# A change to a kernel

A Trainium2 kernel in Tile for eight cores. Each change is traced through the code before it is run; then its result is given, and at the end why.

## The inputs

From the reference program:

~~~python
D_MODEL = 1024
BATCH = 1
SEQ = 512
DEPTH = 1
MIX_WIDTH = D_MODEL
ATT_WIDTH = MIX_WIDTH // 2
ATT_HEAD_DIM = 64
ATT_HEADS = ATT_WIDTH // ATT_HEAD_DIM
ROT_DIM = ATT_HEAD_DIM // 4
ROPE_THETA = 500000.0
MOBA_BLOCK = 256
MOBA_TOPK = 3
Q_CHUNK = 128
MLSTM_WIDTH = MIX_WIDTH - ATT_WIDTH
MLSTM_HEADS = 4
MLSTM_HEAD_DIM = MLSTM_WIDTH // MLSTM_HEADS
MLSTM_CHUNK = 64
CONV_WIDTH = 4
NORM_EPS = 1e-6
IN_SPLITS = (ATT_WIDTH,) * 4 + (MLSTM_WIDTH,) * 5 + (MLSTM_HEADS,) * 2
kernel_name = 'hybrid_moba_mlstm_block'
_drawn_inputs = setup_float32
def setup_float32(seed: int = 0) -> dict:
    key = jax.random.key(0)
    ks = jax.random.split(key, 12)
    f32 = jnp.float32
    nrm = lambda k, shape: jax.random.normal(k, shape, f32)
    in_cols = sum(IN_SPLITS)
    return {
        'x': nrm(ks[0], (BATCH, SEQ, D_MODEL)),
        'pre_norm_g': 1.0 + 0.05 * nrm(ks[1], (DEPTH, D_MODEL)),
        'w_in': nrm(ks[2], (DEPTH, D_MODEL, in_cols)) * D_MODEL ** -0.5,
        'mlstm_i_bias': 0.1 * nrm(ks[3], (DEPTH, MLSTM_HEADS)),
        'mlstm_f_bias': jnp.linspace(3.0, 6.0, MLSTM_HEADS, dtype=f32)[None, :] + 0.01 * nrm(ks[4], (DEPTH, MLSTM_HEADS)),
        'conv_w': nrm(ks[5], (DEPTH, CONV_WIDTH, 2 * MLSTM_WIDTH)) * CONV_WIDTH ** -0.5,
        'conv_b': 0.01 * nrm(ks[6], (DEPTH, 2 * MLSTM_WIDTH)),
        'attn_out_g': 1.0 + 0.05 * nrm(ks[7], (DEPTH, ATT_WIDTH)),
        'mlstm_out_g': 1.0 + 0.05 * nrm(ks[8], (DEPTH, MLSTM_WIDTH)),
        'w_out': nrm(ks[9], (DEPTH, MIX_WIDTH, D_MODEL)) * MIX_WIDTH ** -0.5,
        'post_norm_g': 1.0 + 0.05 * nrm(ks[10], (DEPTH, D_MODEL)),
    }
def setup_float32(seed=0):
    import zlib
    import numpy as np
    out = dict(_drawn_inputs(seed))
    spreads = {}
    factors = {'mlstm_i_bias': 200.0, 'conv_b': 8.0, 'mlstm_out_g': 12.237, 'attn_out_g': 3.435}
    for name, (base, spread) in spreads.items():
        noise = np.random.default_rng([zlib.crc32(name.encode()), seed]).standard_normal(out[name].shape)
        drawn = base * np.exp(spread * noise) if base else spread * noise
        out[name] = jnp.asarray(drawn.astype(out[name].dtype))
    for name, factor in factors.items():
        out[name] = (out[name] * factor).astype(out[name].dtype)
    return out
def setup_inputs():
    return {k: jnp.asarray(v).astype(jnp.bfloat16) for k, v in setup_float32(0).items()}
~~~

## The kernel

This version passes the check below.

~~~python
import numpy as np
import concourse.bass as bass
from concourse.replica_groups import get_cc_xor_peer_info
from concourse import mybir
F32 = mybir.dt.float32
BF = mybir.dt.bfloat16
A = mybir.AluOpType
AF = mybir.ActivationFunctionType
X = mybir.AxisListType.X
EPS = 1e-6
BIG = 1e30
def input_shard_spec():
    return {}
def _rope_tables():
    import ml_dtypes
    half = 8
    inv = np.power(np.float32(500000.0), -np.arange(half, dtype=np.float32) * np.float32(2.0 / 16))
    ang = np.arange(512, dtype=np.float32)[:, None] * inv[None, :]
    cos, sin = np.cos(ang).T, np.sin(ang).T
    c = np.ones((128, 512), np.float32)
    s = np.zeros((128, 512), np.float32)
    r = np.zeros((128, 128), np.float32)
    for h in range(2):
        o = 64 * h
        c[o : o + 8] = cos
        c[o + 8 : o + 16] = cos
        s[o : o + 8] = sin
        s[o + 8 : o + 16] = sin
        for i in range(8):
            r[o + 8 + i, o + i] = -1.0
            r[o + i, o + 8 + i] = 1.0
    return np.concatenate([c, s, r], axis=1).astype(ml_dtypes.bfloat16)
def _sum_table():
    import ml_dtypes
    p, m = np.arange(128)[:, None], np.arange(128)[None, :]
    return (p % 64 == m % 64).astype(ml_dtypes.bfloat16)
def kernel(tc, ins, outs):
    with tc.manual_schedule():
        _body(tc, ins, outs)
def _body(tc, ins, outs):
    nc = tc.nc
    x = ins["x"][0]
    w_in = ins["w_in"][0]
    w_out = ins["w_out"][0]
    out = outs[0][0]
    g = nc.gpsimd
    V = nc.vector
    S = nc.scalar
    T = nc.tensor
    from contextlib import ExitStack
    with ExitStack() as es:
        P = es.enter_context(tc.sbuf_pool(name="main", bufs=1))
        PS = es.enter_context(tc.psum_pool(name="psum", bufs=1))
        def sb(shape, dt, name):
            return P.tile(shape, dt, name=name)
        def bank(i, shape, dt=F32):
            return PS.tile(shape, dt, name=f"b{i}")
        xt = sb([128, 4, 1024], BF, "xt")
        xv = x.rearrange("(t p) d -> p t d", p=128)
        wt = sb([128, 8, 642], BF, "wt")
        wv = w_in.rearrange("(k p) c -> p k c", p=128)
        rope = sb([128, 1152], BF, "rope")
        ropeD = nc.inline_tensor(_rope_tables(), name="rope_tab")
        wo = sb([128, 8, 1024], BF, "wo")
        prg = sb([8, 128], BF, "prg")
        prm = sb([12, 128], BF, "prm")
        pbias = sb([128, 2], BF, "pbias")
        pfg = sb([128, 8], F32, "pfg")
        pf = sb([128, 12], F32, "pf")
        gB = sb([128, 512], BF, "gB")
        xres = sb([128, 512], BF, "xres")
        nc.sync.dma_start(out=xt[:, 0, :], in_=xv[:, 0, :])
        nc.sync.dma_start(out=xt[:, 1, :], in_=xv[:, 1, :])
        nc.sync.dma_start(out=prg[:], in_=ins["pre_norm_g"][0].rearrange("(k p) -> k p", p=128))
        for t in range(2, 4):
            nc.sync.dma_start(out=xt[:, t, :], in_=xv[:, t, :])
        warm = sb([128, 512], BF, "warm")
        V.memset(warm[:], 0.0)
        onet = sb([128, 1], F32, "onet")
        epst = sb([128, 1], F32, "epst")
        tmp1 = sb([128, 1], F32, "tmp1")
        V.memset(onet[:], 1.0)
        V.memset(epst[:], EPS)
        S.activation(tmp1[:], onet[:], AF.Sqrt)
        idf = sb([128, 128], F32, "idf")
        idb = sb([128, 128], BF, "idb")
        onesf = sb([128, 128], F32, "onesf")
        g.memset(idf[:], 0.0)
        g.affine_select(out=idf[:], in_=idf[:], compare_op=A.not_equal, fill=1.0, base=0, pattern=[[-1, 128]], channel_multiplier=1)
        V.tensor_copy(idb[:], idf[:])
        g.memset(onesf[:], 1.0)
        pid = nc.partition_id()
        j4 = pid % 4
        base = pid * 128 + (pid // 4) * 1536
        def ldw(gi, pos):
            nc.sync.dma_start(out=wt[:, :, pos * 128 : pos * 128 + 128], in_=wv[:, :, bass.ds(base + 512 * gi, 128)])
        ldw(2, 4)
        with nc.allow_non_contiguous_dma(reason="gate columns"):
            nc.sync.dma_start(out=wt[:, :, 640:641], in_=wv[:, :, bass.ds(4608 + j4, 1)])
            nc.sync.dma_start(out=wt[:, :, 641:642], in_=wv[:, :, bass.ds(4612 + j4, 1)])
        ldw(1, 1)
        ldw(0, 0)
        nc.sync.dma_start(out=rope[:], in_=ropeD[:, :])
        ldw(3, 2)
        nc.sync.dma_start(out=wt[:, :, 384:512], in_=wv[:, :, bass.ds(j4 * 128 + 4096, 128)])
        row = lambda ap, n: ap.rearrange("(o p) -> o p", o=n)
        c4 = bass.ds(j4 * 128, 128)
        cw = ins["conv_w"][0].rearrange("j (w c) -> (j w) c", w=2)
        g.dma_start(out=prm[2:10, :], in_=cw[:, c4])
        g.dma_start(out=prm[10:12, :], in_=row(ins["conv_b"][0], 2)[:, c4])
        with nc.allow_non_contiguous_dma(reason="small params"):
            g.dma_start(out=pbias[:, 0:1], in_=ins["mlstm_i_bias"][0, bass.ds(j4, 1)].partition_broadcast(128))
            g.dma_start(out=pbias[:, 1:2], in_=ins["mlstm_f_bias"][0, bass.ds(j4, 1)].partition_broadcast(128))
        g.dma_start(out=prm[0:1, :], in_=row(ins["attn_out_g"][0, c4], 1))
        g.dma_start(out=prm[1:2, :], in_=row(ins["mlstm_out_g"][0, c4], 1))
        wov = w_out.rearrange("(k p) c -> p k c", p=128)
        for q in range(4):
            nc.sync.dma_start(out=wo[:, 2 * q : 2 * q + 2, :], in_=wov[:, 2 * q : 2 * q + 2, :])
        for h in range(2):
            nc.sync.dma_start(out=gB[64 * h : 64 * h + 64, :], in_=ins["post_norm_g"][0, 512 * h : 512 * h + 512].partition_broadcast(64))
            nc.sync.dma_start(out=xres[64 * h : 64 * h + 64, :], in_=x[bass.ds(pid * 64, 64), 512 * h : 512 * h + 512])
        L = sb([128, 128], F32, "L")
        send = sb([128, 8, 130], BF, "send")
        recv = sb([128, 8, 130], BF, "recv")
        Lb = sb([128, 128], BF, "Lb")
        sumD = nc.inline_tensor(_sum_table(), name="sum_tab")
        nc.sync.dma_start(out=Lb[:], in_=sumD[:, :])
        def dummies(wp, n):
            for _ in range(n):
                T.matmul(wp[:], warm[:, 0:128], warm[:], start=True, stop=True)
        hT = sb([128, 8, 512], BF, "hT")
        ssA = sb([128, 4], F32, "ssA")
        ssB = sb([128, 4], F32, "ssB")
        lnv = sb([128, 4], F32, "lnv")
        rstd = sb([128, 4], F32, "rstd")
        dgx = sb([128, 4, 128], BF, "dgx")
        junk = sb([128, 512], BF, "junk")
        junk2 = sb([128, 512], BF, "junk2")
        pgp = bank(4, [128, 8], BF)
        wp7 = bank(5, [128, 512])
        dummies(wp7, 6)
        T.transpose(pgp[:], prg[:], idb[0:8, 0:8])
        def stats(t):
            c = slice(t, t + 1)
            S.activation(junk[:], xt[:, t, 0:512], AF.Square, accum_out=ssA[:, c])
            V.tensor_tensor_reduce(junk2[:], xt[:, t, 512:1024], xt[:, t, 512:1024], 1.0 / 1024, EPS, A.mult, A.add, ssB[:, c])
        def root(t):
            c = slice(t, t + 1)
            S.activation(lnv[:, c], ssA[:, c], AF.Sqrt, scale=1.0 / 1024, bias=ssB[:, c])
        def scale(t):
            c = slice(t, t + 1)
            V.reciprocal(rstd[:, c], lnv[:, c])
            V.tensor_scalar(dgx[:, t, :], idb[:], rstd[:, c], None, A.mult)
        def transp(t, tp):
            for k in range(8):
                T.matmul(tp[k // 2][:, k % 2, (t % 2) * 128 : (t % 2) * 128 + 128], xt[:, t, k * 128 : k * 128 + 128], dgx[:, t, :], start=True, stop=True)
        def evac(hf, tp):
            def one(k, eng):
                o = hT[:, k, 256 * hf : 256 * hf + 256]
                i = tp[k // 2][:, k % 2, :]
                if eng is S:
                    S.activation(o, i, AF.Copy, scale=pfg[:, k : k + 1])
                else:
                    eng.tensor_scalar(o, i, pfg[:, k : k + 1], None, A.mult)
            def pair(q, eng):
                o = hT[:, 2 * q : 2 * q + 2, 256 * hf : 256 * hf + 256]
                eng.tensor_tensor(o, tp[q][:], pfg[:, 2 * q : 2 * q + 2].unsqueeze(2).to_broadcast([128, 2, 256]), A.mult)
            one(0, S)
            pair(1, V)
            one(1, S)
            one(4, S)
            pair(3, V)
            one(5, S)
        def projv(vp, hf, nv):
            for t2 in range(2):
                t = 2 * hf + t2
                for k in range(8):
                    T.matmul(vp[:, t2, 0:nv], hT[:, k, t * 128 : t * 128 + 128], wt[:, k, 512 : 512 + nv], start=k == 0, stop=k == 7)
        tp0 = [bank(q, [128, 2, 256]) for q in range(4)]
        stats(0)
        root(0)
        stats(1)
        scale(0)
        root(1)
        transp(0, tp0)
        dummies(wp7, 2)
        stats(2)
        scale(1)
        root(2)
        transp(1, tp0)
        dummies(wp7, 1)
        V.tensor_copy(pfg[:], pgp[:])
        stats(3)
        scale(2)
        root(3)
        scale(3)
        evac(0, tp0)
        tp1 = [bank(4 + q, [128, 2, 256]) for q in range(4)]
        transp(2, tp1)
        transp(3, tp1)
        evac(1, tp1)
        def params(i):
            pfp = bank(i, [128, 12], BF)
            T.transpose(pfp[:], prm[:], idb[0:12, 0:12])
            V.tensor_copy(pf[:], pfp[:])
        korder = (0, 2, 3, 1, 4, 6, 7, 5)
        def proj_T(ps, c0, lo=0, hi=8):
            for n in range(lo, hi):
                k = korder[n]
                T.matmul(ps, wt[:, k, c0 : c0 + 128], hT[:, k, :], start=n == 0, stop=n == 7)
        def attn_arm():
            with tc.sbuf_pool(name="attn", bufs=1) as ap:
                N = lambda shape, dt, name: ap.tile(shape, dt, name=name)
                msk = N([128, 512], F32, "msk")
                g.memset(msk[:], 0.0)
                g.affine_select(out=msk[:, 384:512], in_=msk[:, 384:512], compare_op=A.is_ge, fill=-BIG, base=0, pattern=[[-1, 128]], channel_multiplier=1)
                gh = N([128, 1], F32, "gh")
                g.memset(send[:, :, 128:130], 0.0)
                vS = N([128, 4, 2, 65], BF, "vS")
                g.memset(vS[:, :, :, 64:65], 1.0)
                S.activation(tmp1[:], onet[:], AF.Tanh)
                qb = [N([128, 512], BF, f"qb{w}") for w in range(2)]
                t1 = [N([128, 512], BF, f"t1{w}") for w in range(2)]
                t2 = [N([128, 512], BF, f"t2{w}") for w in range(2)]
                kr = N([128, 512], BF, "kr")
                qh = [N([128, 512], BF, f"qh{h}") for h in range(2)]
                for h in range(2):
                    g.memset(qh[h][64 * (1 - h) : 64 * (1 - h) + 64, :], 0.0)
                vp = bank(0, [128, 4, 128])
                def vproj(lo, hi):
                    for m in range(lo, hi):
                        t, k = m // 8, m % 8
                        T.matmul(vp[:, t, :], hT[:, k, t * 128 : t * 128 + 128], wt[:, k, 512:640], start=k == 0, stop=k == 7)
                vproj(0, 16)
                params(6)
                g.tensor_scalar(gh[:], pf[:, 0:1], 0.5, None, A.mult)
                kps = bank(1, [128, 512])
                proj_T(kps[:], 128)
                S.activation(qb[0][:], kps[:], AF.Copy)
                qps = bank(2, [128, 512])
                proj_T(qps[:], 0, 0, 4)
                rk = bank(3, [128, 512])
                T.matmul(rk[:], rope[:, 1024:1152], qb[0][:], start=True, stop=True)
                proj_T(qps[:], 0, 4, 8)
                S.activation(qb[1][:], qps[:], AF.Copy, scale=0.125)
                V.tensor_tensor(t1[0][:], qb[0][:], rope[:, 0:512], A.mult)
                V.tensor_tensor(t2[0][:], rk[:], rope[:, 512:1024], A.mult)
                V.tensor_tensor(kr[:], t1[0][:], t2[0][:], A.add)
                vproj(16, 26)
                rq = bank(5, [128, 512])
                T.matmul(rq[:], rope[:, 1024:1152], qb[1][:], start=True, stop=True)
                vproj(26, 32)
                V.tensor_tensor(t1[1][:], qb[1][:], rope[:, 0:512], A.mult)
                V.tensor_tensor(t2[1][:], rq[:], rope[:, 512:1024], A.mult)
                for h in range(2):
                    sl = slice(64 * h, 64 * h + 64)
                    V.tensor_tensor(qh[h][sl, :], t1[1][sl, :], t2[1][sl, :], A.add)
                S.activation(vS[:, :, :, 0:64], vp[:].rearrange("p t (h d) -> p t h d", h=2), AF.Copy)
                thz, thm, azc = (N([128, 512], F32, n) for n in ("thz", "thm", "azc"))
                mzc = N([128, 256], F32, "mzc")
                gz = N([128, 512], F32, "gz")
                nm, rl = (N([128, 4, 2], F32, n) for n in ("nm", "rl"))
                O = N([128, 4, 128], BF, "O")
                ssq = N([128, 4], F32, "ssq")
                oj = N([128, 128], F32, "oj")
                order = [(i, h) for i in (3, 2, 1, 0) for h in range(2)]
                ps_, pTs, ops, tps = {}, {}, {}, {}
                sv = send[:].rearrange("p (t h) f -> p t h f", h=2)
                g.memset(send[:, :, 128:130], 0.0)
                sms = {}
                def score(n):
                    i, h = order[n]
                    w = 128 * (i + 1)
                    sps = bank(1 + n % 2, [128, 512])
                    T.matmul(sps[:, 0:w], qh[h][:, i * 128 : i * 128 + 128], kr[:, 0:w], start=True, stop=True)
                    sms[n] = sps
                def top(n):
                    i, h = order[n]
                    w = 128 * (i + 1)
                    sm = N([128, 512], F32, f"sm{n % 3}")
                    V.tensor_tensor_reduce(sm[:, 0:w], sms[n][:, 0:w], msk[:, 512 - w : 512], -1.0, 3.0e38, A.add, A.min, nm[:, i, h : h + 1])
                    sms[n] = sm
                def ex(n):
                    i, h = order[n]
                    w = 128 * (i + 1)
                    p = N([128, 512], BF, f"p{n % 3}")
                    S.activation(p[:, 0:w], sms[n][:, 0:w], AF.Exp, scale=-1.0, bias=nm[:, i, h : h + 1])
                    ps_[n] = p
                def trans(n):
                    i, h = order[n]
                    ptp = bank((3, 6)[n % 2], [128, 4, 128], BF)
                    for jb in range(i + 1):
                        T.transpose(ptp[:, jb, :], ps_[n][:, jb * 128 : jb * 128 + 128], idb[:])
                    pTs[n] = ptp
                def ev(n, eng):
                    i, h = order[n]
                    pT = N([128, 4, 128], BF, f"pT{n % 3}")
                    if eng is S:
                        S.activation(pT[:, 0 : i + 1, :], pTs[n][:, 0 : i + 1, :], AF.Copy)
                    else:
                        V.tensor_copy(pT[:, 0 : i + 1, :], pTs[n][:, 0 : i + 1, :])
                    pTs[n] = pT
                def pv(n):
                    i, h = order[n]
                    if h == 0:
                        ops[i] = bank((5, 0)[i % 2], [128, 130])
                    for jb in range(i + 1):
                        T.matmul(ops[i][:, 65 * h : 65 * h + 65], pTs[n][:, jb, :], vS[:, jb, h, :], start=jb == 0, stop=jb == i)
                def rec(i):
                    V.reciprocal(rl[:, i, :].unsqueeze(2), ops[i][:].rearrange("p (h d) -> p h d", h=2)[:, :, 64:65])
                def mul(i):
                    ov = ops[i][:].rearrange("p (h d) -> p h d", h=2)
                    V.tensor_tensor(
                        O[:, i, :].rearrange("p (h d) -> p h d", h=2), ov[:, :, 0:64], rl[:, i, :].unsqueeze(2).to_broadcast([128, 2, 64]), A.mult
                    )
                def sqr(i):
                    S.activation(oj[:], O[:, i, :], AF.Square, accum_out=ssq[:, i : i + 1])
                def ssend():
                    for hh in range(2):
                        sl = slice(64 * hh, 64 * hh + 64)
                        S.activation(sv[sl, :, hh, 128:129], ssq[sl, :].unsqueeze(2), AF.Copy)
                def transO(i):
                    if i % 2:
                        tps[i // 2] = bank((1, 7)[i // 2], [128, 256], BF)
                    T.transpose(tps[i // 2][:, (i % 2) * 128 : (i % 2) * 128 + 128], O[:, i, :], idb[:])
                def finish(b):
                    V.tensor_tensor(
                        send[:, 4 * b : 4 * b + 4, 0:64],
                        tps[b][:].rearrange("p (d t) -> p d t", d=4),
                        gz[:, 256 * b : 256 * b + 256].rearrange("p (d t) -> p d t", d=4),
                        A.mult,
                    )
                azp = bank(7, [128, 512])
                mzp = bank(4, [128, 512])
                one2 = N([128, 1], F32, "one2")
                g.memset(one2[:], 1.0)
                th1z, th1m = N([128, 512], F32, "th1z"), N([128, 256], F32, "th1m")
                mz = lambda lo: proj_T(mzp[:], 384, lo, lo + 2)
                dumb = lambda n, w: [T.matmul(dmy[:, 0:w], warm[:, 0:128], warm[:, 0:w], start=True, stop=True) for _ in range(n)]
                proj_T(azp[:], 256, 0, 4)
                score(0)
                top(0)
                ex(0)
                score(1)
                top(1)
                ex(1)
                proj_T(azp[:], 256, 4, 8)
                score(2)
                top(2)
                ex(2)
                score(3)
                top(3)
                ex(3)
                trans(0)
                ev(0, V)
                mz(0)
                score(4)
                top(4)
                ex(4)
                trans(1)
                ev(1, V)
                score(5)
                top(5)
                S.activation(thz[:], azp[:], AF.Tanh, scale=0.5)
                g.tensor_scalar(th1z[:], thz[:], 1.0, gh[:, 0:1], A.add, A.mult)
                ex(5)
                S.activation(azc[:], azp[:], AF.Copy)
                g.tensor_tensor(gz[:], th1z[:], azc[:], A.mult)
                pv(0)
                mz(2)
                trans(2)
                ev(2, V)
                pv(1)
                rec(3)
                score(6)
                top(6)
                ex(6)
                mul(3)
                trans(3)
                ev(3, V)
                mz(4)
                score(7)
                top(7)
                ex(7)
                trans(4)
                ev(4, V)
                pv(2)
                pv(3)
                rec(2)
                trans(5)
                ev(5, V)
                mul(2)
                mz(6)
                S.activation(thm[:], mzp[:], AF.Tanh, scale=0.5)
                g.tensor_scalar(th1m[:], thm[:, 0:256], 1.0, one2[:, 0:1], A.add, A.mult)
                transO(3)
                trans(6)
                ev(6, V)
                pv(4)
                pv(5)
                rec(1)
                trans(7)
                ev(7, V)
                S.activation(mzc[:], mzp[:, 0:256], AF.Copy)
                g.tensor_tensor(send[:, 0:4, 64:128], th1m[:].rearrange("p (d t) -> p d t", d=4), mzc[:].rearrange("p (d t) -> p d t", d=4), A.mult)
                g.tensor_copy(L[:], Lb[:])
                sqr(3)
                mul(1)
                transO(2)
                pv(6)
                pv(7)
                rec(0)
                finish(1)
                mul(0)
                sqr(2)
                sqr(1)
                dmy = bank(2, [128, 512])
                dumb(1, 256)
                transO(1)
                dumb(1, 256)
                transO(0)
                sqr(0)
                ssend()
                V.scalar_tensor_tensor(
                    send[:, 4:8, 64:128],
                    thm[:, 256:512].rearrange("p (d t) -> p d t", d=4),
                    1.0,
                    mzp[:, 256:512].rearrange("p (d t) -> p d t", d=4),
                    A.add,
                    A.mult,
                )
                finish(0)
                dumb(8, 512)
        def mlstm_arm():
            with tc.sbuf_pool(name="ml", bufs=1) as ap:
                N = lambda shape, dt, name: ap.tile(shape, dt, name=name)
                U = N([128, 128], F32, "U")
                tri = N([128, 128], F32, "tri")
                zero = N([128, 1], F32, "zero")
                bias2 = N([128, 2], F32, "bias2")
                vS = N([128, 4, 129], BF, "vS")
                onesb = N([128, 512], BF, "onesb")
                ub, dg = {}, {}
                for pos in (1, 0):
                    ub[pos] = N([128, 515], BF, f"ub{pos}")
                    dg[pos] = N([128, 5, 128], BF, f"dg{pos}")
                gh = N([128, 1], F32, "gh")
                g.tensor_copy(bias2[:], pbias[:])
                g.affine_select(out=U[:], in_=onesf[:], compare_op=A.is_ge, fill=0.0, base=0, pattern=[[1, 128]], channel_multiplier=-1)
                g.memset(zero[:], 0.0)
                g.memset(ub[1][:, 0:3], 0.0)
                g.memset(ub[0][:, 0:3], 0.0)
                g.memset(onesb[:], 1.0)
                g.memset(vS[:, :, 128:129], 1.0)
                g.memset(send[:, :, 64:130], 0.0)
                def taps(pos):
                    g.tensor_tensor(
                        dg[pos][:], idf[:].unsqueeze(1).to_broadcast([128, 5, 128]), pf[:, 2 + pos : 12 : 2].unsqueeze(2).to_broadcast([128, 5, 128]), A.mult
                    )
                gp = N([128, 2, 4], F32, "gp")
                sp = N([128, 4], F32, "sp")
                vraw = N([128, 4, 128], F32, "vraw")
                vsum = N([128, 4], F32, "vsum")
                nvm = N([128, 4], F32, "nvm")
                S.activation(tmp1[:], onet[:], AF.Softplus)
                vps = [bank(b, [128, 2, 130]) for b in range(2)]
                projv(vps[0], 0, 130)
                params(3)
                taps(1)
                g.memset(tri[:], BIG)
                g.affine_select(out=tri[:], in_=tri[:], compare_op=A.is_gt, fill=0.0, base=0, pattern=[[-1, 128]], channel_multiplier=1)
                taps(0)
                g.tensor_scalar(gh[:], pf[:, 1:2], 0.25, None, A.mult)
                projv(vps[1], 1, 130)
                for b in range(2):
                    V.tensor_tensor(
                        gp[:, :, 2 * b : 2 * b + 2], vps[b][:, :, 128:130].rearrange("p t w -> p w t"), bias2[:].unsqueeze(2).to_broadcast([128, 2, 2]), A.add
                    )
                S.activation(sp[:], gp[:, 1, :], AF.Softplus, scale=-1.0)
                S.activation(tmp1[:], onet[:], AF.Tanh)
                kps = bank(4, [128, 512])
                cum = N([128, 4], F32, "cum")
                V.tensor_tensor_scan(cum[:, 0:3], onesf[:, 0:3], sp[:, 0:3], 0.0, A.mult, A.add)
                for k in range(8):
                    if k == 4:
                        sm = bank(6, [128, 16])
                        T.matmul(sm[:, 0:4], U[:], sp[:], start=True, stop=False)
                        T.matmul(sm[:, 1:4], onesf[:], cum[:, 0:3], start=False, stop=True)
                    proj_T(kps[:], 128, k, k + 1)
                acol, Bc = N([128, 4], F32, "acol"), N([128, 4], F32, "Bc")
                V.tensor_tensor(acol[:], gp[:, 0, :], sm[:, 0:4], A.add)
                V.tensor_copy(Bc[:], sm[:, 0:4])
                for t in range(4):
                    S.activation(vraw[:, t, :], vps[t // 2][:, t % 2, 0:128], AF.Copy, accum_out=vsum[:, t : t + 1])
                g.tensor_scalar(nvm[:], vsum[:], -1.0 / 128, None, A.mult)
                g.tensor_tensor(vS[:, :, 0:128], vraw[:], nvm[:].unsqueeze(2).to_broadcast([128, 4, 128]), A.add)
                S.activation(ub[1][:, 3:515], kps[:], AF.Copy)
                aB = bank(7, [128, 512])
                for t in range(4):
                    T.matmul(aB[:, t * 128 : t * 128 + 128], acol[:, t : t + 1].to_broadcast([128, 128]), idf[:], start=True, stop=True)
                qps = bank(2, [128, 512])
                proj_T(qps[:], 0)
                Mr = N([128, 512], F32, "Mr")
                V.tensor_tensor_scan(Mr[:], aB[:], zero[:, 0:1].to_broadcast([128, 512]), 0.0, A.max, A.max)
                th, r, cps = {}, {}, {}
                for pos in (1, 0):
                    th[pos] = N([128, 512], F32, f"th{pos}")
                    r[pos] = N([128, 512], BF, f"r{pos}")
                def conv(ps, pos, lo, hi):
                    T.matmul(ps, dg[pos][:, 4, :], onesb[:, lo:hi], start=True, stop=False)
                    for jj in range(4):
                        T.matmul(ps, dg[pos][:, jj, :], ub[pos][:, jj + lo : jj + hi], start=False, stop=jj == 3)
                MD = N([128, 4, 128], F32, "MD")
                Mi = N([128, 4, 128], F32, "Mi")
                mc = N([128, 4], F32, "mc")
                g.tensor_tensor(Mi[:], Mr[:].rearrange("p (j t) -> p j t", j=4), idf[:].unsqueeze(1).to_broadcast([128, 4, 128]), A.mult)
                E = N([128, 4, 640], F32, "E")
                mt, em = N([128, 4], F32, "mt"), N([128, 4], F32, "em")
                def off(j):
                    S.activation(E[:, j, 128 : 512 - 128 * j], Mr[:, (j + 1) * 128 :], AF.Exp, scale=-1.0, bias=acol[:, j : j + 1])
                off(0)
                for j in range(4):
                    V.scalar_tensor_tensor(MD[:, j, :], Mr[:, j * 128 : j * 128 + 128], acol[:, j : j + 1], tri[:], A.subtract, A.add)
                V.reduce_sum(mc[:], Mi[:], axis=X)
                V.tensor_tensor(mt[:], Bc[:], mc[:], A.subtract)
                cps1 = bank(5, [128, 512])
                conv(cps1[:], 1, 0, 512)
                S.activation(ub[0][:, 3:515], qps[:], AF.Copy)
                S.activation(E[:, :, 0:128], MD[:], AF.Exp, scale=-1.0)
                cq = [bank(3, [128, 256]), bank(0, [128, 256])]
                for b in range(2):
                    conv(cq[b][:], 0, 256 * b, 256 * b + 256)
                S.activation(th[1][:], cps1[:], AF.Tanh, scale=0.5)
                off(1)
                for b in range(2):
                    sl = slice(256 * b, 256 * b + 256)
                    S.activation(th[0][:, sl], cq[b][:], AF.Tanh, scale=0.5)
                V.scalar_tensor_tensor(r[1][:], th[1][:], 1.0, cps1[:], A.add, A.mult)
                for b in range(2):
                    sl = slice(256 * b, 256 * b + 256)
                    V.scalar_tensor_tensor(r[0][:, sl], th[0][:, sl], 1.0, cq[b][:], A.add, A.mult)
                off(2)
                S.activation(em[:], mt[:], AF.Exp, scale=2.0)
                g.tensor_scalar(em[:], em[:], 1.0e36, EPS, A.min, A.mult)
                ogp = bank(4, [128, 512])
                proj_T(ogp[:], 256, 0, 4)
                tho, G = N([128, 512], F32, "tho"), N([128, 512], F32, "G")
                kS, qS = r[1], r[0]
                wS = []
                sbk = [bank(b, [128, 512]) for b in (5, 2, 7, 3)]
                def sc(j, lo, hi):
                    lo = max(lo, 128 * j)
                    T.matmul(sbk[j][:, lo - 128 * j : hi - 128 * j], kS[:, j * 128 : j * 128 + 128], qS[:, lo:hi], start=True, stop=True)
                sc(0, 0, 256)
                sc(1, 0, 256)
                for j in range(4):
                    sc(j, 256, 512)
                w = [N([128, 512 - 128 * j], BF, f"w{j}") for j in range(4)]
                def weigh(j, lo, hi):
                    V.scalar_tensor_tensor(w[j][:, lo:hi], sbk[j][:, lo:hi], 0.25 * 128 ** -0.5, E[:, j, lo:hi], A.mult, A.mult)
                weigh(0, 0, 256)
                weigh(0, 256, 512)
                weigh(1, 0, 384)
                weigh(2, 0, 256)
                weigh(3, 0, 128)
                wS = w
                nps = [bank(b, [128, 130]) for b in (0, 1, 6, 5)]
                nq, d2, vr, c = (N([128, 4], F32, n) for n in ("nq", "d2", "vr", "c"))
                nj = N([128, 128], F32, "nj")
                st = N([128, 3, 6], F32, "st")
                mv = N([128, 4, 2], F32, "mv")
                proj_T(ogp[:], 256, 4, 7)
                def num(t):
                    for j in range(t + 1):
                        T.matmul(nps[t][:, 0:129], wS[j][:, (t - j) * 128 : (t - j) * 128 + 128], vS[:, j, :], start=j == 0, stop=j == t)
                def stat(t):
                    S.activation(nq[:, t : t + 1], nps[t][:, 128:129], AF.Copy)
                    S.activation(nj[:], nps[t][:, 0:128], AF.Square, scale=128.0 ** -0.5, accum_out=mv[:, t, 1:2])
                num(0)
                stat(0)
                proj_T(ogp[:], 256, 7, 8)
                S.activation(tho[:], ogp[:], AF.Tanh, scale=0.5)
                g.tensor_scalar(G[:], tho[:], 1.0, gh[:, 0:1], A.add, A.mult)
                g.tensor_copy(L[:], Lb[:])
                S.activation(tmp1[:], onet[:], AF.Sqrt)
                num(1)
                num(2)
                num(3)
                wp0 = bank(2, [128, 512])
                dummies(wp0, 5)
                for t in (1, 2):
                    V.bn_stats(st[:, t - 1, :], nps[t][:, 0:128])
                    V.tensor_copy(nq[:, t : t + 1], nps[t][:, 128:129])
                V.tensor_copy(nq[:, 3:4], nps[3][:, 128:129])
                V.bn_stats(st[:, 2, :], nps[3][:, 0:128])
                V.scalar_tensor_tensor(d2[:], nq[:], EPS, nq[:], A.mult, A.mult)
                V.bn_aggr(mv[:, 1, :], st[:, 0, :])
                V.bn_aggr(mv[:, 2, :], st[:, 1, :])
                V.tensor_tensor(d2[:], d2[:], em[:], A.max)
                V.bn_aggr(mv[:, 3, :], st[:, 2, :])
                V.tensor_tensor(vr[:], mv[:, :, 1], d2[:], A.add)
                S.activation(c[:], vr[:], AF.Sqrt)
                V.reciprocal(c[:], c[:])
                hm = N([128, 4, 128], BF, "hm")
                tps = [bank(b, [128, 256], BF) for b in (3, 7)]
                for t in range(4):
                    if t % 2 == 0:
                        S.activation(hm[:, t, :], nps[t][:, 0:128], AF.Copy, scale=c[:, t : t + 1])
                    else:
                        V.tensor_scalar(hm[:, t, :], nps[t][:, 0:128], c[:, t : t + 1], None, A.mult)
                    T.transpose(tps[t // 2][:, (t % 2) * 128 : (t % 2) * 128 + 128], hm[:, t, :], idb[:])
                for b in range(2):
                    V.tensor_tensor(
                        send[:, 4 * b : 4 * b + 4, 0:64],
                        tps[b][:].rearrange("p (d t) -> p d t", d=4),
                        G[:, 256 * b : 256 * b + 256].rearrange("p (d t) -> p d t", d=4),
                        A.mult,
                    )
                dummies(bank(4, [128, 512]), 8)
        with tc.If(pid < 4) as cmp:
            attn_arm()
        with cmp.Else():
            mlstm_arm()
        with tc.collective(replica_groups=[list(range(8))], shared_outs=[recv[:]], sems=1) as cc:
            (rsem,) = cc.sems
            cc.remote_dma_broadcast_einops(recv[:], send[:], remote_sem=rsem, rearrange="R p S f -> S p R f")
            cc.wait_inc(rsem, 16, acquire=[recv[:]])
        S.activation(tmp1[:], onet[:], AF.Sqrt)
        ya = bank(0, [128, 512])
        ym = bank(1, [128, 512])
        sm = bank(2, [128, 8])
        sr = sb([128, 1], F32, "sr")
        ra, ra2 = sb([128, 1], F32, "ra"), sb([128, 1], F32, "ra2")
        yms, y, yg = sb([128, 512], F32, "yms"), sb([128, 512], F32, "y"), sb([128, 512], F32, "yg")
        def outp(ps, lhs, k0):
            for k in range(k0, k0 + 4):
                for h in range(2):
                    T.matmul(ps[64 * h : 64 * h + 64, :], lhs[:, k - k0, :], wo[:, k, 512 * h : 512 * h + 512], start=k == k0, stop=k == k0 + 3)
        hg = sb([128, 4, 64], BF, "hg")
        V.tensor_tensor(hg[:], recv[:, 4:8, 0:64], recv[:, 0:4, 64:128], A.mult)
        T.matmul(sm[:].rearrange("p (k f) -> p k f", k=4), Lb[:], recv[:, 0:4, 128:130], start=True, stop=True)
        outp(ya, recv[:, 0:4, 0:64], 0)
        V.reduce_sum(sr[:], sm[:], axis=X)
        outp(ym, hg, 4)
        S.activation(ra[:], sr[:], AF.Sqrt, scale=1.0 / 512, bias=epst[:, 0:1])
        V.reciprocal(ra2[:], ra[:])
        S.activation(yms[:], ya[:], AF.Copy, scale=ra2[:, 0:1])
        sy = sb([128, 2], F32, "sy")
        yj = sb([128, 512], F32, "yj")
        sm2 = bank(3, [128, 2])
        for h in range(2):
            sl = slice(256 * h, 256 * h + 256)
            V.tensor_tensor(y[:, sl], ym[:, sl], yms[:, sl], A.add)
            S.activation(yj[:, sl], y[:, sl], AF.Square, accum_out=sy[:, h : h + 1])
            T.matmul(sm2[:, 0:1], L[:], sy[:, h : h + 1], start=h == 0, stop=h == 1)
        V.tensor_tensor(yg[:], y[:], gB[:], A.mult)
        rb, rb2 = sb([128, 1], F32, "rb"), sb([128, 1], F32, "rb2")
        S.activation(rb[:], sm2[:, 0:1], AF.Sqrt, scale=1.0 / 1024, bias=epst[:, 0:1])
        V.reciprocal(rb2[:], rb[:])
        mine = sb([128, 512], BF, "mine")
        V.scalar_tensor_tensor(mine[:], yg[:], rb2[:, 0:1], xres[:], A.mult, A.add)
        every = sb([128, 7, 512], BF, "every")
        total = 0
        with tc.collective(replica_groups=[list(range(8))], shared_outs=[every[:]], sems=1) as cc:
            (rsem,) = cc.sems
            for arm in tc.SwitchCoreId([mybir.EngineType.Pool], n=128):
                rank = arm.logical % 8
                if rank:
                    peer = get_cc_xor_peer_info(arm.logical, rank, node_id_4=arm.node_id_4)
                    cc.remote_dma(
                        every[:, rank - 1, :], mine[:], remote_sem=rsem, pid=peer.peer_pid, routing_id=peer.peer_routing_id, dma_engine_mask=peer.peer_dma_mask
                    )
                else:
                    cc.wait_entry_barrier(synchronizes=[every[:]])
                    total = sum(bin(get_cc_xor_peer_info(arm.logical + r, r, node_id_4=arm.node_id_4).peer_dma_mask).count("1") for r in range(1, 8))
                    cc.wait_inc(rsem, total, acquire=[every[:]])
        ov = out.rearrange("(r t) (h c) -> h t r c", r=8, h=2)
        with tc.If(pid == 0):
            for h in range(2):
                nc.sync.dma_start(out=ov[h][:, 0, :], in_=mine[64 * h : 64 * h + 64, :])
            for h in range(2):
                nc.sync.dma_start(out=ov[h][:, 1:8, :], in_=every[64 * h : 64 * h + 64, :, :])
~~~

## The check

Each version is built for the chip and then run in the instruction-level simulator with its race detector on. The run must end, and the outputs must be finite and agree with the reference within bounds. A version can fail by a data race, a semaphore race, a deadlock, NaN or inf, wrong values, a read of memory that it has not written, or a refusal by the build. The simulator fills memory that was never written with NaN and refuses most reads of bytes that still belong to an earlier tile. Tile gives a tile its slot at its first write; tiles of one tag take their slots in the order in which the code first writes them, while other ready work may be reordered; a deadlock over slots is found when the kernel is built.

## Change 1, to the kernel above

~~~diff
--- before.py
+++ after.py
@@ -33,7 +33,7 @@
 def _sum_table():
     import ml_dtypes
     p, m = np.arange(128)[:, None], np.arange(128)[None, :]
-    return (p % 64 == m % 64).astype(ml_dtypes.bfloat16)
+    return np.concatenate([p % 32 == m % 32, p // 32 == m[:, 0:4]], axis=1).astype(ml_dtypes.bfloat16)
 def kernel(tc, ins, outs):
     with tc.manual_schedule():
         _body(tc, ins, outs)
@@ -67,8 +67,8 @@
         pbias = sb([128, 2], BF, "pbias")
         pfg = sb([128, 8], F32, "pfg")
         pf = sb([128, 12], F32, "pf")
-        gB = sb([128, 512], BF, "gB")
-        xres = sb([128, 512], BF, "xres")
+        gB = sb([128, 256], BF, "gB")
+        xres = sb([128, 2, 256], BF, "xres")
         nc.sync.dma_start(out=xt[:, 0, :], in_=xv[:, 0, :])
         nc.sync.dma_start(out=xt[:, 1, :], in_=xv[:, 1, :])
         nc.sync.dma_start(out=prg[:], in_=ins["pre_norm_g"][0].rearrange("(k p) -> k p", p=128))
@@ -116,13 +116,14 @@
         wov = w_out.rearrange("(k p) c -> p k c", p=128)
         for q in range(4):
             nc.sync.dma_start(out=wo[:, 2 * q : 2 * q + 2, :], in_=wov[:, 2 * q : 2 * q + 2, :])
-        for h in range(2):
-            nc.sync.dma_start(out=gB[64 * h : 64 * h + 64, :], in_=ins["post_norm_g"][0, 512 * h : 512 * h + 512].partition_broadcast(64))
-            nc.sync.dma_start(out=xres[64 * h : 64 * h + 64, :], in_=x[bass.ds(pid * 64, 64), 512 * h : 512 * h + 512])
+        for q in range(4):
+            cq = slice(256 * q, 256 * q + 256)
+            nc.sync.dma_start(out=gB[32 * q : 32 * q + 32, :], in_=ins["post_norm_g"][0, cq].partition_broadcast(32))
+            nc.sync.dma_start(out=xres[32 * q : 32 * q + 32], in_=x.rearrange("(w b) c -> b w c", w=2)[bass.ds(pid * 32, 32), :, cq])
         L = sb([128, 128], F32, "L")
         send = sb([128, 8, 130], BF, "send")
         recv = sb([128, 8, 130], BF, "recv")
-        Lb = sb([128, 128], BF, "Lb")
+        Lb = sb([128, 132], BF, "Lb")
         sumD = nc.inline_tensor(_sum_table(), name="sum_tab")
         nc.sync.dma_start(out=Lb[:], in_=sumD[:, :])
         def dummies(wp, n):
@@ -265,7 +266,6 @@
                 oj = N([128, 128], F32, "oj")
                 order = [(i, h) for i in (3, 2, 1, 0) for h in range(2)]
                 ps_, pTs, ops, tps = {}, {}, {}, {}
-                sv = send[:].rearrange("p (t h) f -> p t h f", h=2)
                 g.memset(send[:, :, 128:130], 0.0)
                 sms = {}
                 def score(n):
@@ -315,19 +315,22 @@
                     )
                 def sqr(i):
                     S.activation(oj[:], O[:, i, :], AF.Square, accum_out=ssq[:, i : i + 1])
-                def ssend():
-                    for hh in range(2):
-                        sl = slice(64 * hh, 64 * hh + 64)
-                        S.activation(sv[sl, :, hh, 128:129], ssq[sl, :].unsqueeze(2), AF.Copy)
+                def ssend(b):
+                    g.tensor_tensor(
+                        send[:, :, 128 + b].rearrange("p (i q) -> p i q", i=2),
+                        ssq[:, 2 * b : 2 * b + 2].unsqueeze(2).to_broadcast([128, 2, 4]),
+                        Lb[:, 128:132].unsqueeze(1).to_broadcast([128, 2, 4]),
+                        A.mult,
+                    )
                 def transO(i):
                     if i % 2:
                         tps[i // 2] = bank((1, 7)[i // 2], [128, 256], BF)
                     T.transpose(tps[i // 2][:, (i % 2) * 128 : (i % 2) * 128 + 128], O[:, i, :], idb[:])
                 def finish(b):
                     V.tensor_tensor(
-                        send[:, 4 * b : 4 * b + 4, 0:64],
-                        tps[b][:].rearrange("p (d t) -> p d t", d=4),
-                        gz[:, 256 * b : 256 * b + 256].rearrange("p (d t) -> p d t", d=4),
+                        send[:, :, 32 * b : 32 * b + 32],
+                        tps[b][:].rearrange("p (d t) -> p d t", d=8),
+                        gz[:, 256 * b : 256 * b + 256].rearrange("p (d t) -> p d t", d=8),
                         A.mult,
                     )
                 azp = bank(7, [128, 512])
@@ -402,8 +405,8 @@
                 trans(7)
                 ev(7, V)
                 S.activation(mzc[:], mzp[:, 0:256], AF.Copy)
-                g.tensor_tensor(send[:, 0:4, 64:128], th1m[:].rearrange("p (d t) -> p d t", d=4), mzc[:].rearrange("p (d t) -> p d t", d=4), A.mult)
-                g.tensor_copy(L[:], Lb[:])
+                g.tensor_tensor(send[:, :, 64:96], th1m[:].rearrange("p (d t) -> p d t", d=8), mzc[:].rearrange("p (d t) -> p d t", d=8), A.mult)
+                g.tensor_copy(L[:], Lb[:, 0:128])
                 sqr(3)
                 mul(1)
                 transO(2)
@@ -420,12 +423,13 @@
                 dumb(1, 256)
                 transO(0)
                 sqr(0)
-                ssend()
+                ssend(1)
+                ssend(0)
                 V.scalar_tensor_tensor(
-                    send[:, 4:8, 64:128],
-                    thm[:, 256:512].rearrange("p (d t) -> p d t", d=4),
+                    send[:, :, 96:128],
+                    thm[:, 256:512].rearrange("p (d t) -> p d t", d=8),
                     1.0,
-                    mzp[:, 256:512].rearrange("p (d t) -> p d t", d=4),
+                    mzp[:, 256:512].rearrange("p (d t) -> p d t", d=8),
                     A.add,
                     A.mult,
                 )
@@ -581,7 +585,7 @@
                 proj_T(ogp[:], 256, 7, 8)
                 S.activation(tho[:], ogp[:], AF.Tanh, scale=0.5)
                 g.tensor_scalar(G[:], tho[:], 1.0, gh[:, 0:1], A.add, A.mult)
-                g.tensor_copy(L[:], Lb[:])
+                g.tensor_copy(L[:], Lb[:, 0:128])
                 S.activation(tmp1[:], onet[:], AF.Sqrt)
                 num(1)
                 num(2)
@@ -611,9 +615,9 @@
                     T.transpose(tps[t // 2][:, (t % 2) * 128 : (t % 2) * 128 + 128], hm[:, t, :], idb[:])
                 for b in range(2):
                     V.tensor_tensor(
-                        send[:, 4 * b : 4 * b + 4, 0:64],
-                        tps[b][:].rearrange("p (d t) -> p d t", d=4),
-                        G[:, 256 * b : 256 * b + 256].rearrange("p (d t) -> p d t", d=4),
+                        send[:, :, 32 * b : 32 * b + 32],
+                        tps[b][:].rearrange("p (d t) -> p d t", d=8),
+                        G[:, 256 * b : 256 * b + 256].rearrange("p (d t) -> p d t", d=8),
                         A.mult,
                     )
                 dummies(bank(4, [128, 512]), 8)
@@ -626,57 +630,68 @@
             cc.remote_dma_broadcast_einops(recv[:], send[:], remote_sem=rsem, rearrange="R p S f -> S p R f")
             cc.wait_inc(rsem, 16, acquire=[recv[:]])
         S.activation(tmp1[:], onet[:], AF.Sqrt)
-        ya = bank(0, [128, 512])
-        ym = bank(1, [128, 512])
-        sm = bank(2, [128, 8])
-        sr = sb([128, 1], F32, "sr")
-        ra, ra2 = sb([128, 1], F32, "ra"), sb([128, 1], F32, "ra2")
-        yms, y, yg = sb([128, 512], F32, "yms"), sb([128, 512], F32, "y"), sb([128, 512], F32, "yg")
+        ya = [bank(2 * w, [128, 256]) for w in range(2)]
+        ym = [bank(2 * w + 1, [128, 256]) for w in range(2)]
+        sm = bank(6, [128, 4, 2])
+        sm2 = [bank(4, [128, 2]), bank(5, [128, 2])]
+        F = lambda shape, name: sb(shape, F32, name)
+        sr, ra, ra2, sy, rb, rb2 = (F([128, 2], n) for n in ("sr", "ra", "ra2", "sy", "rb", "rb2"))
+        y, yg, yj = F([128, 2, 256], "y"), F([128, 2, 256], "yg"), F([128, 256], "yj")
+        mine, yms = sb([128, 2, 256], BF, "mine"), F([128, 2, 256], "yms")
         def outp(ps, lhs, k0):
-            for k in range(k0, k0 + 4):
-                for h in range(2):
-                    T.matmul(ps[64 * h : 64 * h + 64, :], lhs[:, k - k0, :], wo[:, k, 512 * h : 512 * h + 512], start=k == k0, stop=k == k0 + 3)
+            for k in range(4):
+                for q in range(4):
+                    T.matmul(ps[32 * q : 32 * q + 32, :], lhs[:, k, :], wo[:, k0 + k, 256 * q : 256 * q + 256], start=k == 0, stop=k == 3)
         hg = sb([128, 4, 64], BF, "hg")
         V.tensor_tensor(hg[:], recv[:, 4:8, 0:64], recv[:, 0:4, 64:128], A.mult)
-        T.matmul(sm[:].rearrange("p (k f) -> p k f", k=4), Lb[:], recv[:, 0:4, 128:130], start=True, stop=True)
-        outp(ya, recv[:, 0:4, 0:64], 0)
-        V.reduce_sum(sr[:], sm[:], axis=X)
-        outp(ym, hg, 4)
+        T.matmul(sm[:], Lb[:, 0:128], recv[:, 0:4, 128:130], start=True, stop=True)
+        V.reduce_sum(sr[:], sm[:].rearrange("p k w -> p w k"), axis=X)
         S.activation(ra[:], sr[:], AF.Sqrt, scale=1.0 / 512, bias=epst[:, 0:1])
         V.reciprocal(ra2[:], ra[:])
-        S.activation(yms[:], ya[:], AF.Copy, scale=ra2[:, 0:1])
-        sy = sb([128, 2], F32, "sy")
-        yj = sb([128, 512], F32, "yj")
-        sm2 = bank(3, [128, 2])
-        for h in range(2):
-            sl = slice(256 * h, 256 * h + 256)
-            V.tensor_tensor(y[:, sl], ym[:, sl], yms[:, sl], A.add)
-            S.activation(yj[:, sl], y[:, sl], AF.Square, accum_out=sy[:, h : h + 1])
-            T.matmul(sm2[:, 0:1], L[:], sy[:, h : h + 1], start=h == 0, stop=h == 1)
-        V.tensor_tensor(yg[:], y[:], gB[:], A.mult)
-        rb, rb2 = sb([128, 1], F32, "rb"), sb([128, 1], F32, "rb2")
-        S.activation(rb[:], sm2[:, 0:1], AF.Sqrt, scale=1.0 / 1024, bias=epst[:, 0:1])
-        V.reciprocal(rb2[:], rb[:])
-        mine = sb([128, 512], BF, "mine")
-        V.scalar_tensor_tensor(mine[:], yg[:], rb2[:, 0:1], xres[:], A.mult, A.add)
-        every = sb([128, 7, 512], BF, "every")
-        total = 0
-        with tc.collective(replica_groups=[list(range(8))], shared_outs=[every[:]], sems=1) as cc:
-            (rsem,) = cc.sems
+        for w in range(2):
+            ws = slice(32 * w, 32 * w + 32)
+            outp(ya[w], recv[:, 0:4, ws], 0)
+            outp(ym[w], hg[:, :, ws], 4)
+        for w in range(2):
+            c1 = slice(w, w + 1)
+            S.activation(yms[:, w, :], ya[w][:], AF.Copy, scale=ra2[:, c1])
+            V.tensor_tensor(y[:, w, :], ym[w][:], yms[:, w, :], A.add)
+            S.activation(yj[:], y[:, w, :], AF.Square, accum_out=sy[:, c1])
+            T.matmul(sm2[w][:, 0:1], L[:], sy[:, c1], start=True, stop=True)
+            V.tensor_tensor(yg[:, w, :], y[:, w, :], gB[:], A.mult)
+            S.activation(rb[:, c1], sm2[w][:, 0:1], AF.Sqrt, scale=1.0 / 1024, bias=epst[:, 0:1])
+        for w in range(2):
+            c1 = slice(w, w + 1)
+            V.reciprocal(rb2[:, c1], rb[:, c1])
+            V.scalar_tensor_tensor(mine[:, w, :], yg[:, w, :], rb2[:, c1], xres[:, w, :], A.mult, A.add)
+        every = [sb([128, 2, 1024], BF, f"every{w}") for w in range(2)]
+        def quarters(mask):
+            bits = [b for b in range(16) if mask >> b & 1]
+            n = len(bits) // 4
+            return [sum(1 << b for b in bits[n * q : n * q + n]) for q in range(4)]
+        with tc.collective(replica_groups=[list(range(8))], shared_outs=[e[:] for e in every], sems=2) as cc:
             for arm in tc.SwitchCoreId([mybir.EngineType.Pool], n=128):
                 rank = arm.logical % 8
-                if rank:
-                    peer = get_cc_xor_peer_info(arm.logical, rank, node_id_4=arm.node_id_4)
-                    cc.remote_dma(
-                        every[:, rank - 1, :], mine[:], remote_sem=rsem, pid=peer.peer_pid, routing_id=peer.peer_routing_id, dma_engine_mask=peer.peer_dma_mask
-                    )
-                else:
-                    cc.wait_entry_barrier(synchronizes=[every[:]])
-                    total = sum(bin(get_cc_xor_peer_info(arm.logical + r, r, node_id_4=arm.node_id_4).peer_dma_mask).count("1") for r in range(1, 8))
-                    cc.wait_inc(rsem, total, acquire=[every[:]])
-        ov = out.rearrange("(r t) (h c) -> h t r c", r=8, h=2)
+                peer = get_cc_xor_peer_info(arm.logical, rank, node_id_4=arm.node_id_4)
+                row = 32 * (rank % 4)
+                for w in range(2):
+                    for q, mask in enumerate(quarters(peer.peer_dma_mask)):
+                        cc.remote_dma(
+                            every[w][row : row + 32, rank // 4, 256 * q : 256 * q + 256],
+                            mine[32 * q : 32 * q + 32, w, :],
+                            remote_sem=cc.sems[w],
+                            pid=peer.peer_pid,
+                            routing_id=peer.peer_routing_id,
+                            dma_engine_mask=mask,
+                        )
+                if rank == 0:
+                    total = 0
+                    for r in range(8):
+                        m = get_cc_xor_peer_info(arm.logical + r, r, node_id_4=arm.node_id_4).peer_dma_mask
+                        total += sum(bin(p).count("1") for p in quarters(m))
+                    for w in range(2):
+                        cc.wait_inc(cc.sems[w], total, acquire=[every[w][:]])
+        ov = out.rearrange("(w a p) c -> w p a c", a=2, w=2)
         with tc.If(pid == 0):
-            for h in range(2):
-                nc.sync.dma_start(out=ov[h][:, 0, :], in_=mine[64 * h : 64 * h + 64, :])
-            for h in range(2):
-                nc.sync.dma_start(out=ov[h][:, 1:8, :], in_=every[64 * h : 64 * h + 64, :, :])
+            for w in range(2):
+                nc.sync.dma_start(out=ov[w], in_=every[w][:])
~~~

### Trace

1. Hunks in order.
- `_sum_table` becomes [128,132]: a mod-32 table plus four quadrant-indicator columns.
- `gB` becomes [128,256] and `xres` [128,2,256], filled by four quarter loads each.
- `Lb` becomes [128,132].
- In the attention arm, `sv` goes, `ssend(b)` becomes a GpSimd multiply into `send[:, :, 128+b]`, and `finish` and both gate writes split by eight.
- `L` copies `Lb[:, 0:128]` in both arms. The mLSTM arm's `send` writes split by eight.
- The tail has `ya`/`ym` on banks 0-3, `sm` on 6, `sm2` on 4 and 5, and two halves `w`.
- `every` becomes two [128,2,1024] tiles with two semaphores. Rank 0 sends too, and `wait_entry_barrier` is gone.
- The output is two full DMAs.

2. Table: `p % 32 == m % 32` gives [128,128] and `p // 32 == m[:, 0:4]` gives [128,1] against [1,4], hence [128,4]. The concatenation is 132 wide, matching `Lb[:]`, which one DMA writes whole. Shapes close.

3. Which tokens does a core own? Source `x.rearrange("(w b) c -> b w c", w=2)[bass.ds(pid*32,32), :, cq]` gives token 256w + 32·pid + i, shape [32,2,256]; `xres[32q:32q+32]` has the same shape. `gB` rows 32q..32q+31 hold columns 256q..256q+255. All 128 partitions are written for q = 0..3. The name `cq` also appears in `mlstm_arm`, but it is assigned there and so local.

4. `send` layout: `tps[b]` holds tokens 256b..256b+255, because `transO(i)` uses `tps[i//2]` at column 128·(i%2). Split `(d t)` with d=8, slot d receives tokens 256b+32d+t at columns 32b..32b+31. First: b=0, d=0 is tokens 0-31; middle: b=0, d=5 is 160-191; last: b=1, d=7 is 480-511. This matches step 3. `gz`, `G`, `th1m`, `mzc`, `thm` and `mzp` use the same token order. Gates land in 64:96 for half 0 and 96:128 for half 1.

5. Is every byte of `send` written? Attention: 0:64 by two `finish`, 64:96 by GpSimd, 96:128 by VectorE, 128:130 by memset and `ssend`. mLSTM: memset covers 64:130, and the two writes cover 0:64. Complete in both arms.

6. `ssend(b)`: `send[:, :, 128+b]` viewed `(i q)`, i=2, is [128,2,4] with d=4i+q. `ssq[p, 2b+i]` is token 256b+128i+p, and `Lb[p,128+q]` is one where p//32=q. So d receives exactly tokens 256b+32d+(p mod 32). For b=1, i=1, q=3: d=7, p 96..127, tokens 480..511. All operands are in SBUF, which GpSimd may touch. `sqr(3)`, `sqr(2)`, `sqr(1)` and `sqr(0)` all come first. The earlier memset of these columns is on GpSimd over the same partitions, so each core rewrites only its own sixteen partitions.

7. Receiver: `sm[m,k,w]` sums `recv[p,k,128+w]` over p≡m mod 32. Only one quadrant is nonzero per source and destination, so the sum is that token's square sum for source k. `rearrange("p k w -> p w k")` reduced on the last axis gives `sr` [128,2] in F32. The scale 1/512 covers four sources of 128 channels.

8. `outp`: for each k, q the output is `ps[32q:32q+32,:]`, 32 rows by 256 columns from a [128,32] stationary slice. Does the start for one q destroy another's sum? The four groups lie in separate 32-partition quadrants of one bank. The Trainium skill's PSUM page says a first matmul clears bits only over the bank times the quadrants written, so k=1..3 still accumulate. Starting at partition 96 is a listed column tile position on the TensorE page. `hg` columns 0:32 pair z columns 64:96, and 32:64 pair 96:128, so halves match.

9. Banks: `ya` 0,2; `ym` 1,3; `sm2` 4,5; `sm` 6. All seven tiles are distinct in the tail. Are earlier holders still open? In attention, bank 4 last holds `mzp`, read by the final VectorE gate write; bank 5 `ops`, read by `rec`/`mul`; bank 6 `ptp`, read by `ev`. In mLSTM, bank 4 last holds dummies with no reader, then TensorE writes `sm2[0]` in queue order; 5 and 6 hold `nps`, read by `hm`. No old tile is read after its successor's first write, so no slot cycle appears.

10. Tail arithmetic: `yms`, `y` and `mine` are written per w before use. `L` sums `sy` over the four column quarters of a token, and each `sm2[w]` is a single start/stop matmul. `sy`, `rb` and `rb2` columns are written one per w before each read.

11. Gather: rank r writes `every[w][32(r%4):+32, r//4, 256q:+256]` from `mine[32q:+32, w, :]`. Rank 0, q 0: rows 0-31, plane 0. Rank 5, q 2: rows 32-63, plane 1, columns 512-767. Rank 7, q 3: rows 96-127, plane 1, columns 768-1023. Eight ranks by four q tile [128,2,1024] exactly, without overlap. `ov` gives token 256w+128a+p, and 128(r//4)+32(r%4)=32r, so tokens agree.

12. Counts: a 16-bit mask gives n=4 and four disjoint masks of four; each DMA adds its mask's population to `cc.sems[w]`. `total` sums the same `quarters` over r=0..7 (128 in that case), per semaphore. Truncated bits drop on both sides alike. A mask under four bits would give zero masks, but the printed lines do not show the mask values. Each w has its own semaphore and each wait needs every increment, so no partial fill satisfies it.

13. Does dropping `wait_entry_barrier` leave `every` exposed? That call stood in the only arm without a send; now rank 0 issues `remote_dma` as the other ranks did. Whether `remote_dma` takes the entry barrier is inside the builder, and the Trainium skill does not say. The tiles are new names in a one-buffer pool with no earlier local access, so no earlier use conflicts. The self-send goes through the same call, with xor 0; its acceptance is also unprinted.

14. Reuse of `row`: the lambda's last call precedes the integer assignment, and no later closure uses it. Space grows by about 1 KiB for `every`, offset by `gB`; no total near the limit is indicated.

15. Weighing: layout, sums, banks and counts all agree. The riskiest new access is rank 0's self-send with quartered masks, closed as far as printed by `total += sum(bin(p).count("1") for p in quarters(m))` over r=0..7. The forecast is a pass, with a remaining risk in the unseen mask sizes and barrier handling.

Verdict before the run: it passes the check (chance of passing: 73 in 100).

### Result

The version passed the check.

## Why change 1 passed

A near version was refused by the build:

~~~text
AssertionError: scalar_tensor_tensor: in0 and in1 cannot both be in PSUM; an instruction reads at most one non-scalar input from PSUM (copy one to SBUF first)
~~~

From that version to this one:

~~~diff
--- before.py
+++ after.py
@@ -638,5 +638,5 @@
         sr, ra, ra2, sy, rb, rb2 = (F([128, 2], n) for n in ("sr", "ra", "ra2", "sy", "rb", "rb2"))
         y, yg, yj = F([128, 2, 256], "y"), F([128, 2, 256], "yg"), F([128, 256], "yj")
-        mine = sb([128, 2, 256], BF, "mine")
+        mine, yms = sb([128, 2, 256], BF, "mine"), F([128, 2, 256], "yms")
         def outp(ps, lhs, k0):
             for k in range(4):
@@ -655,5 +655,6 @@
         for w in range(2):
             c1 = slice(w, w + 1)
-            V.scalar_tensor_tensor(y[:, w, :], ya[w][:], ra2[:, c1], ym[w][:], A.mult, A.add)
+            S.activation(yms[:, w, :], ya[w][:], AF.Copy, scale=ra2[:, c1])
+            V.tensor_tensor(y[:, w, :], ym[w][:], yms[:, w, :], A.add)
             S.activation(yj[:], y[:, w, :], AF.Square, accum_out=sy[:, c1])
             T.matmul(sm2[w][:, 0:1], L[:], sy[:, c1], start=True, stop=True)
~~~

The easiest place to break was the sum that joins the two projections. Both `ya[w]` and `ym[w]` are PSUM banks. The near version fed both as tensors to one instruction, `V.scalar_tensor_tensor(y[:, w, :], ya[w][:], ra2[:, c1], ym[w][:], A.mult, A.add)`, and the build stopped it: "an instruction reads at most one non-scalar input from PSUM". The PSUM skill page states the same limit and adds that the chip reads the second input as zeros without an error.

Here `S.activation(yms[:, w, :], ya[w][:], AF.Copy, scale=ra2[:, c1])` scales `ya` into `yms`, an SBUF tile, and `V.tensor_tensor(y[:, w, :], ym[w][:], yms[:, w, :], A.add)` has one PSUM input. The earlier kernel had the same split through its own `yms`.

The other joins agree. Slot d of half b carries tokens 256b+32d to 256b+32d+31, which `xres` and `ov` use too. The eight ranks tile each `every[w]` as 4 row blocks by 2 planes. `total` recounts the same `quarters` masks that the sends use, and each half has its own semaphore, whose `cc.wait_inc` guards the output read through `acquire=[every[w][:]]`.

The trace in hindsight. The forecast was right. Steps 4, 6, 8, 11 and 12 carried it: token order, square sums, PSUM quadrants, gather tiling and increment counts. Step 14 is false in part: "Space grows by about 1 KiB for `every`, offset by `gB`". `every` goes from 7·512·2 = 7168 bytes per partition to 2·2·1024·2 = 8192, so that part is right, but "offset by `gB`" is not: `gB` shrinks by only 512 bytes. The step leaves out `yj`, which shrinks from 2048 to 1024 bytes and with `gB` more than covers the growth. Step 10 passed over the PSUM inputs of the `y` sum, the place where the near version failed. Steps 12 and 13 rested on unprinted mask sizes, barrier handling and self-send; the result settles these for the check only, the chip not run.

To carry over. When an evacuation and an add out of two PSUM banks are rewritten, count the non-scalar PSUM inputs of each VectorE instruction; one must first be copied to SBUF.
